# A change to a kernel

A Trainium2 kernel in raw Bass. Each change is traced through the code before it is run; then its result is given, and at the end why.

## The inputs

From the reference program:

~~~python
D_MODEL = 1024
BATCH = 1
SEQ = 512
DEPTH = 1
S5_GROUP = 16
S5_WIDTH = D_MODEL // 2
S5_GROUPS = S5_WIDTH // S5_GROUP
S5_STATE = 64
S5_DT_MIN = 0.001
S5_DT_MAX = 0.1
GLA_HEADS = 4
GLA_VAL_WIDTH = D_MODEL // 2
GLA_DV = GLA_VAL_WIDTH // GLA_HEADS
GLA_DK = GLA_DV // 2
GLA_KEY_WIDTH = GLA_HEADS * GLA_DK
GLA_GATE_RANK = 16
GLA_TAU = 16.0
GLA_CHUNK = 64
D_FF = ((8 * D_MODEL // 3 + 255) // 256) * 256
EPS = 1e-6
IN_SIZES = (S5_WIDTH, GLA_KEY_WIDTH, GLA_KEY_WIDTH, GLA_VAL_WIDTH, GLA_VAL_WIDTH,
            GLA_GATE_RANK, D_MODEL, D_MODEL)
IN_COLS = sum(IN_SIZES)
_first_inputs = first_inputs
_narrow_inputs = first_inputs
LRU_WIDTH = D_MODEL * 5 // 4
LRU_HEADS = 10
LRU_HEAD_DIM = LRU_WIDTH // LRU_HEADS
LRU_C = 8.0
LRU_CONV = 4
POOL_WIDTH = D_MODEL
POOL_WINDOWS = (2, 4, 8, 16)
POOL_GROUPS = len(POOL_WINDOWS)
POOL_GROUP_DIM = POOL_WIDTH // POOL_GROUPS
N_BRANCHES = 2
IN_WIDTH = LRU_WIDTH + POOL_WIDTH + N_BRANCHES * D_MODEL
FFN_CONV = 3
def setup_inputs(seed=0):
    out = dict(first_inputs(seed))
    for name, value in second_inputs(seed + 1).items():
        if name != "x":
            out[name + "_2"] = value
    return out
def setup_inputs(seed=0):
    import zlib
    import numpy as np
    out = dict(_drawn_inputs(seed))
    spreads = {}
    factors = {'s5_glu_b': 3.228,
     'g_mix_2': 8.0,
     'w_in_2': 8.0,
     'b_gate_2': 64.0,
     'conv_a_w_2': 64.0,
     'conv_a_b_2': 64.0,
     'wa_f_2': 64.0,
     'ba_f_2': 64.0,
     'wx_f_2': 64.0,
     'bx_f_2': 64.0,
     'lam_f_2': 64.0,
     'wa_b_2': 64.0,
     'ba_b_2': 64.0,
     'wx_b_2': 64.0,
     'bx_b_2': 64.0,
     'lam_b_2': 64.0,
     'w_pool_2': 8.0,
     'b_pool_2': 64.0,
     'pool_scale_2': 8.0,
     'p_a_2': 64.0,
     'p_b_2': 8.0,
     'w_out_2': 8.0,
     'g_ffn_2': 8.0,
     'w_up_2': 8.0,
     'conv_f_w_2': 8.0,
     'conv_f_b_2': 64.0,
     'w_down_2': 8.0}
    for name, (base, spread) in spreads.items():
        noise = np.random.default_rng([zlib.crc32(name.encode()), seed]).standard_normal(out[name].shape)
        drawn = base * np.exp(spread * noise) if base else spread * noise
        out[name] = __import__('jax').numpy.asarray(drawn.astype(out[name].dtype))
    for name, factor in factors.items():
        out[name] = (out[name] * factor).astype(out[name].dtype)
    return out
~~~

## The kernel

This version passes the check below. Parts that the changes do not touch are left out, as marked.

~~~python
import numpy as np
import concourse.bass as bass
from concourse import mybir
from contextlib import ExitStack
F32 = mybir.dt.float32
F32R = mybir.dt.float32r
U32 = mybir.dt.uint32
ALU = mybir.AluOpType
ACT = mybir.ActivationFunctionType
P = 128
S = 512
D = 1024
# ... lines 13 to 33 left out
DV, DK, CHUNK = 128, 64, 64
NCH = S // CHUNK
PAIRS = S // P
# ... lines 37 to 47 left out
EDGE = max(WINDOWS) // 2
# ... lines 49 to 57 left out
    at = head_step(h)
    return M2["wp"][0] + 1 + at // KD, at % KD
def unit_begins(i):
    at = KD * (i - M2["wp"][0] - 1)
# ... lines 62 to 75 left out
    before = [t.base + t.local for t in tallies]
# ... lines 77 to 88 left out
    before = [t.base + t.local for t in tallies]
# ... lines 90 to 101 left out
    at, out = 0, {}
# ... lines 103 to 115 left out
def build(nc, A, out):
    ctx = ExitStack()
    with ctx:
        def sem(name):
            return ctx.enter_context(nc.semaphore(name))
# ... lines 121 to 134 left out
        ut = put("ut", [P, 2, S])
# ... lines 136 to 140 left out
        causal = put("causal", [P, P])
# ... lines 142 to 198 left out
        ek = put("ek", [P, 2, S], at=at_kb(0))
        q_heads = put("q_heads", [P, 2, 2, S], at=at_kb(4))
        q_f, eq = q_heads[:, 0, :, :], q_heads[:, 1, :, :]
        k_f = put("k_f", [P, 2, S], at=at_kb(12))
        v_t = put("v_t", [P, PAIRS, 4 * DV], at=at_kb(16))
        r_f = put("r_f", [P, 4, S], at=at_kb(24))
        st = put("st", [P, 2, NCH + 1, DV], at=at_kb(32))
        decay = put("decay", [P, 2, NCH], at=at_kb(100))
        kend_t = put("kend_t", [P, PAIRS, 2, P], at=at_kb(102))
        s_t = put("s_t", [P, 2, 4, P], at=at_kb(106))
# ... lines 209 to 237 left out
        bank = [ctx.enter_context(nc.psum_tensor(f"bank{i}", [P, S], F32)) for i in range(4)]
        xb_all = ctx.enter_context(nc.psum_tensor("xb", [P, 4, S], F32))
        DB = [bank[0:2], bank[2:4]]
        XB = [xb_all[:, i, :] for i in range(4)]
# ... lines 242 to 269 left out
        roots_used = sem("roots_used")
        spread = sem("spread")
        u_ready = sem("u_ready")
        dve_step = sem("dve_step")
# ... lines 274 to 319 left out
        kend_in = sem("kend_in")
        scores_out = sem("scores_out")
        masked = sem("masked")
# ... lines 323 to 325 left out
        o_kept = sem("o_kept")
# ... lines 327 to 362 left out
        def pool_banks(nb):
            return XB[0:2], XB[2:4], DB[(nb + M2["wp"][0]) % 2], XB[0:2]
# ... lines 365 to 369 left out
        def _(sp):
# ... lines 371 to 388 left out
            def trig_to_dram():
                sp.wait_ge(trig_ready, 4)
                for m in range(4):
                    at = 2 * STEP5 * P
                    js = slice(4 * m, 4 * m + 4)
# ... lines 394 to 437 left out
            def mixer1(nb):
# ... lines 439 to 442 left out
                def table(m):
                    sp.dma_start(tab[m][:, :], tab_kept[m]).then_inc(tab_in[m], 16)
                    for i in range(4):
                        rows = slice(F5 * i, F5 * (i + 1))
                        sp.dma_start(kw5[m][rows, :, rows],
                                     taps_kept[rows, m, :].rearrange("p (d f) -> p d f", f=F5)).then_inc(tab_in[m], 16)
# ... lines 449 to 487 left out
            def first_loads(src):
                for q in range(4):
                    cols = slice(q * S, (q + 1) * S)
# ... lines 491 to 505 left out
            for t in range(2):
                tok = slice(t * S // 2, (t + 1) * S // 2)
                for k, n in STORES[t]:
                    sp.wait_ge(out_ready, KD * t + k + n)
                    sp.dma_start(out[k * P:(k + n) * P, tok].rearrange("(m p) s -> p m s", p=P), x[:, k:k + n, tok])\
# ... lines 511 to 513 left out
        def _(pool):
            steps = Tally(pool_step)
            def then(ins):
                ins.then_inc(pool_step, 1)
                pool.wait_ge(pool_step, steps.step())
# ... lines 519 to 538 left out
            then(pool.memset(causal[:, :], 1.0))
            then(pool.affine_select(out=causal[:, :], in_=causal[:, :], compare_op=ALU.is_ge, fill=0.0, base=0,
                                    pattern=[[1, P]], channel_multiplier=-1))
            pool.memset(causal[0:CHUNK, CHUNK:P], 0.0)
# ... lines 543 to 552 left out
        def _(act):
            def high(nb, it, width):
# ... lines 555 to 558 left out
                act.activation(whi[s][:, 0:width], raw[s][:, 0:width], ACT.Copy).then_inc(w_hi, 1)
# ... lines 560 to 564 left out
            def then(ins):
                ins.then_inc(act_step, 1)
                act.wait_ge(act_step, steps.step())
# ... lines 568 to 577 left out
            def turn_sines(g):
                act.wait_ge(turned, g + 1)
                act.wait_ge(trig_ready, g)
                act.activation(turn_s[:, :], ut[:, 0, :], ACT.Sin, scale=float(np.pi))
                then(act.activation(turn_c[:, :], ut[:, 0, :], ACT.Abs))
                act.activation(turn_c[:, :], turn_c[:, :], ACT.Sin, scale=-float(np.pi), bias=half_pi)
                act.activation(turn_q[:, :], turn_s[:, :], ACT.Square, scale=float(np.sqrt(2.0))).then_inc(sines, 1)
            def row_dt():
                act.wait_ge(row_in, 16)
                act.activation(lam_row[:, 2, :], lam_row[:, 2, :], ACT.Exp).then_inc(row_exp, 1)
            def row_angles():
                act.wait_ge(row_ready, 2)
                act.activation(lam_row[:, 0, :], lam_row[:, 0, :], ACT.Exp)
                act.activation(row_c[:, :], ut[:, 1, :], ACT.Sin, scale=0.5)
                then(act.activation(row_d[:, :], ut[:, 1, :], ACT.Abs))
                act.activation(row_d[:, :], row_d[:, :], ACT.Sin, scale=-0.5, bias=half_pi).then_inc(row_sines, 1)
            def keep_taps():
                act.wait_ge(taps_done, 1)
                act.activation(taps[:, :, :], XB[2], ACT.Copy).then_inc(taps_kept_in, 1)
            def mixer1(nb):
                widths = 16 * [UNIT] + 10 * [4 * 2 * P] + 4 * [UNIT]
                def bank_of(i, m):
                    return DB[(nb + i) % 2][m][:, :]
                def log_gate():
                    for m in range(2):
                        act.wait_ge(z_neg, m + 1)
                        b = VECS["gla_a_up_b"] + m
                        last = act.activation(lt[:, m, :], XB[m][:, :], ACT.Abs, bias=vec[:, b:b + 1])
                    then(last)
                    then(act.activation(lt[:, :, :], lt[:, :, :], ACT.Exp, scale=-1.0))
                    act.activation(lt[:, :, :], lt[:, :, :], ACT.Ln, bias=ones[:, 0:1]).then_inc(ln_out, 1)
                def decays():
                    act.wait_ge(bcum, 2)
                    act.wait_ge(spilled, 16 * KD)
                    act.activation(eq[:, :, :], la[:, :, :], ACT.Exp, scale=1.0 / 16)
                    act.activation(ek[:, :, :], la[:, :, :], ACT.Exp, scale=-1.0 / 16).then_inc(exps_out, 1)
                def decay_rest():
                    act.wait_ge(rest_ready, 1)
                    act.activation(lt[:, :, :], lt[:, :, :], ACT.Exp, scale=1.0 / 16).then_inc(rest_exp, 1)
                def keep_kend():
                    act.wait_ge(kend_out, 1)
                    for half in range(2):
                        act.activation(kend_t[:, 2 * half:2 * half + 2, :, :], XB[half][:, :], ACT.Copy)\
                            .then_inc(kend_in, 1)
                def keep_o(p):
# ... lines 623 to 630 stand in the diff
                def sigmoids(u):
                    act.wait_ge(gates_in, u + 1)
                    g, n = (gate_s, u) if u < 4 else (gate_g, u - 4)
                    act.activation(g[:, 2 * n:2 * n + 2, :], g[:, 2 * n:2 * n + 2, :], ACT.Sigmoid)\
                        .then_inc(gate_ready, 1)
                def gelu_z(m):
                    act.wait_ge(y5_out, m + 1)
                    act.activation(z_f[:, m, :].rearrange("p (c s) -> p s c", s=STEP5),
                                   XB[2].rearrange("p (s c) -> p s c", s=STEP5), ACT.Gelu_apprx_tanh)\
                        .then_inc(z_act, 1)
                def high_z(m):
                    act.wait_ge(o_out, PAIRS)
                    act.wait_ge(yg_ready, PAIRS)
                    act.wait_ge(z_act, m + 1)
                    act.activation(z_hi[:, m, :], z_f[:, m, :], ACT.Copy).then_inc(z_high, 1)
                def high_mix(u):
                    for m in range(2 * u, 2 * u + 2):
                        act.wait_ge(mix_sum, m + 1)
                        act.activation(mix_hi_1[:, m, :], gate_s[:, m, :], ACT.Copy).then_inc(mix_high, 1)
                def glu(u):
                    i = M1["glu"] + u
                    act.wait_ge(pe_done, nb + i + 1)
                    for m in range(2):
                        if u:
                            act.wait_ge(glu_used, m + 1)
                        b = VECS["s5_glu_b"] + 2 * u + m
                        a = act.activation(ut[:, m, :], bank_of(i, m), ACT.Sigmoid, bias=vec[:, b:b + 1])
                        a.then_inc(glu_act, 1)
                jobs = {1: [guess_roots], 2: [log_gate], 4: [decays], 7: [decay_rest],
                        M1["r"] + 2: [lambda: silu_r(0)], M1["r"] + 3: [lambda: silu_r(1)]}
                for u in range(8):
                    jobs.setdefault(M1["gs"] + u + 2, []).append(lambda u=u: sigmoids(u))
                jobs[PAIR_FIRST + 1].insert(0, keep_kend)
                for p in range(PAIRS):
                    at = jobs[PAIR_FIRST + 1 + p]
                    at.insert(len(at) - 1, lambda p=p: keep_o(p))
                    at.insert(len(at) - 1, guess_roots)
                for m, i in enumerate(DRIVE5):
                    jobs.setdefault(i + 2, []).insert(0, lambda m=m: gelu_z(m))
                for m in range(4):
                    jobs.setdefault(M1["pgla"] + m, []).append(lambda m=m: high_z(m))
                for u in range(2):
                    jobs.setdefault(M1["glu"] + u + 1, []).append(lambda u=u: glu(u))
                for u in range(4):
# ... lines 675 to 679 left out
            def mixer2(nb):
# ... lines 681 to 688 left out
                def lru_functions(h):
# ... lines 690 to 695 left out
                    for n, (name, dst) in enumerate((("ba", ut), ("bx", lru_i[:, q, :, :]))):
                        for d in range(2):
                            c = VECS[name + "_" + "fb"[d] + "_2"] + h
                            last = act.activation(dst[:, d, :], XB[2 * d + n][:, :], ACT.Tanh, scale=0.5,
# ... lines 700 to 704 left out
                    for n, func, dst, ready in ((1, ACT.Exp, lru_a, lru_exp), (0, ACT.Tanh, lru_v, lru_th)):
                        for d in range(2):
                            c = d * HEADS + h
                            last = act.activation(dst[:, q, d, :], ut[:, d, :], func, scale=lam[:, n, c:c + 1],
# ... lines 709 to 805 left out
            def final_gains():
                def gain(m, tok):
                    c = VECS["g_final_2"] + m
                    act.activation(x[:, m, tok], x[:, m, tok], ACT.Identity, scale=vec[:, c:c + 1]).then_inc(gained, 1)
                halves = [slice(t * S // 2, (t + 1) * S // 2) for t in range(2)]
                act.wait_ge(acc_ready, ACC_BEFORE_LAST + 1)
                for m in range(KD - 2):
                    gain(m, slice(0, S))
# ... lines 814 to 820 left out
            def first_high():
                act.dma_start(vec[:, 0:KD], A["vec"][:, 0:KD]).then_inc(vec_first, 16)
                act.wait_ge(vec_first, 16)
                act.activation(first_gain[:, :], vec[:, VECS["ffn1_norm"]:VECS["ffn1_norm"] + KD], ACT.Copy)\
                    .then_inc(gain_kept, 1)
                act.wait_ge(gain_kept, 1)
                for k in range(KD):
# ... lines 828 to 830 left out
                    if k % 2 == 0:
                        q = k // 2
                        cols = slice(q * S, (q + 1) * S)
                        act.wait_ge(piece_in[q], 16)
                        act.activation(whi[0][:, cols], raw[0][:, cols], ACT.Copy)\
                            .then_inc(piece_hi if q < 3 else w_hi, 1)
            def first_square(k0, k1):
                for k in range(k0, k1):
                    act.activation(first_squares[:, k, :], x[:, k, :], ACT.Square).then_inc(first_sq, 1)
# ... lines 840 to 848 left out
        def _(pe):
# ... lines 850 to 854 left out
            def first_unit():
                w = whi[0], wlo[0]
                for k in range(KD):
# ... lines 858 to 861 left out
                    cols = [slice((2 * k + m) * P, (2 * k + m + 1) * P) for m in range(2)]
# ... lines 863 to 897 left out
            def unit(nb, it, K, M, hi, lo, ready=None, between={}):
# ... lines 899 to 902 left out
                for k in range(K):
# ... lines 904 to 907 left out
                    for m in range(M):
                        at = (k * M + m) * P
                        last = product(DB[s][m][:, :], (whi[s], wlo[s]), slice(at, at + P),
# ... lines 911 to 914 left out
            def sum_squares(accs=(acc,)):
                pe.wait_ge(acc_ready, nacc.step())
                for n, a in enumerate(accs):
                    for c in range(4):
                        last = pe.matmul(XB[0][F5 * c:F5 * (c + 1), n * P:(n + 1) * P], ones[:, 0:F5],
# ... lines 920 to 922 left out
            def spread_roots(width=P, columns=False, at=0):
                pe.wait_ge(roots_made, n_made.step())
                for c in range(4):
                    row = slice(F5 * c, F5 * c + 1)
                    last = pe.matmul(xb_all[:, c, at:at + width], ones[row, :], roots[row, 0:width], start=True, stop=True)
                if columns:
                    last = pe.matmul(XB[0][:, 2 * P:2 * P + 4], roots[:, 0:P], ident[:, ::F5], start=True, stop=True)
# ... lines 930 to 936 left out
            def build_taps():
                pe.wait_ge(read_ready, STEP5 + 1)
                for j in range(T5):
                    m, rows = j // 4, slice(F5 * (j % 4), F5 * (j % 4 + 1))
                    for part in range(2):
                        last = pe.matmul(XB[2][rows, m * P:(m + 1) * P], b_in[:, part, j, :],
                                         read_all[:, 0:STEP5, part, j, :], start=part == 0, stop=part == 1)
                last.then_inc(taps_done, 1)
            def last_pair(nb, tiles):
                for t in range(2):
                    tok = slice(t * S // 2, (t + 1) * S // 2)
                    for j in range(2):
# ... lines 949 to 952 left out
                        for k in range(tiles):
# ... lines 954 to 959 left out
                            last = product(DB[s][t][:, 0:S // 2], (whi[s], wlo[s]), slice(k * P, (k + 1) * P),
                                           hhi[:, k, tok], hlo[:, k, tok], k == 0, k == tiles - 1)
                        last.then_inc(tail_out, 1)
                half_sums(1, sq, last_sq, n_sq)
                for _ in range(IDLE):
                    pe.matmul(XB[0][:, P:2 * P], ident[:, :], ident[:, :], start=True, stop=True)
                half_spread(1)
            n_sq = Tally(last_sq)
            def half_sums(t, src, ready, tally):
                pe.wait_ge(ready, tally.step())
                for c in range(2 * t, 2 * t + 2):
                    at = c if src is acc else 4 + c
                    last = pe.matmul(XB[2 * t][:, at:at + 1], src[:, c * P:(c + 1) * P], ones[:, 0:1],
                                     start=True, stop=True)
                last.then_inc(sums_out, 1)
            def half_spread(t):
                pe.wait_ge(rs_ready, n_root.step())
                for c in range(2 * t, 2 * t + 2):
                    last = pe.matmul(XB[2 * t + 1][:, c * P:(c + 1) * P],
                                     nstat[:, c:c + 1].broadcast_to([P, P]), ident[:, :], start=True, stop=True)
# ... lines 980 to 1009 left out
                        rolled(pe, KD // 2 - 1, down_turn, [])
                        last_pair(nb + KD - 2, tiles)
                    else:
                        rolled(pe, KD // 2, down_turn, [])
                    nb += KD
                    hs[0] += tiles
                us[0] += KD
            def mixer1(nb):
                def a_up():
                    pe.wait_ge(aup_in, 16)
                    pe.wait_ge(alow_ready, 1)
                    for m in range(2):
                        last = pe.matmul(XB[m][:, :], aup[:, m * P:(m + 1) * P], alow[:, :], start=True, stop=True)
                    last.then_inc(aup_out, 1)
                def a_low():
                    pe.wait_ge(low_ready, 1)
                    pe.wait_ge(roots_used, 1)
                    for r in range(2):
                        for j in range(4):
                            at = 4 * r + j
                            last = pe.matmul(XB[3][F5 * j:F5 * (j + 1), :], low_w[:, at * F5:(at + 1) * F5],
                                             x[:, at, :], start=r == 0, stop=r == 1)
                    last.then_inc(alow_out, 1)
                def v_unit(i, side):
                    s = (nb + i) % 2
                    pe.wait_ge(w_lo, nb + i + 1)
                    pe.wait_ge(evac[s], (nb + i) // 2)
                    for t in range(PAIRS):
                        dst = DB[s][t // 2][:, (t % 2) * 2 * P:(t % 2 + 1) * 2 * P]
                        tok = slice(t * P, (t + 1) * P)
                        for k in range(KD):
                            if (t * KD + k) % 4 == 0:
                                for job in side.get((t * KD + k) // 4, ()):
                                    job()
                            cols = slice(k * 2 * P, (k + 1) * 2 * P)
                            pe.matmul(dst, uhi[:, k, tok], whi[s][:, cols], start=k == 0, stop=False)
                            pe.matmul(dst, uhi[:, k, tok], wlo[s][:, cols], start=False, stop=False)
                            last = pe.matmul(dst, ulo[:, k, tok], whi[s][:, cols], start=False, stop=k == KD - 1)
                    last.then_inc(pe_done, 1)
                def turn_kend():
                    pe.wait_ge(gla_in, 1)
                    for p in range(PAIRS):
                        for g in range(2):
                            at = ((p % 2) * 2 + g) * P
                            last = pe.transpose(XB[p // 2][:, at:at + P], k_f[:, g, p * P:(p + 1) * P], ident[:, :])
# ... lines 1055 to 1073 stand in the diff
                    pe.wait_ge(kend_in, 2)
                    for c in range(2):
                        rows_t = slice(c * CHUNK, (c + 1) * CHUNK)
                        for h in range(4):
                            g, rows = head(h)
                            last = pe.matmul(XB[c][rows, g * P:(g + 1) * P],
# ... lines 1080 to 1103 stand in the diff
                    last.then_inc(sums_out, 1)
                def o_spread(p):
                    spread_roots(at=2 * P)
                def drive(m):
                    pe.wait_ge(tab_in[m], 80)
                    s = (nb + M1["s5"] + m // 2) % 2
                    pe.wait_ge(evac[s], (nb + M1["s5"] + m // 2) // 2 + 1)
                    if m == 0:
                        pe.wait_ge(z_neg, 2)
                        pe.wait_ge(ln_out, 1)
                    else:
                        pe.wait_ge(bu_read, m)
                        pe.wait_ge(z_act, m)
                    for part in range(2):
                        for s in range(STEP5):
                            at = (2 * s + part) * P
                            for i in range(4):
                                rows = slice(F5 * i, F5 * (i + 1))
                                last = pe.matmul(XB[i][:, part * C5:(part + 1) * C5], tab[m][rows, at:at + P],
                                                 s5in[m][rows, s, :], start=s == 0, stop=s == STEP5 - 1)
                    last.then_inc(bu_out, 1)
                def read_out(m):
                    pe.wait_ge(kw_ready, m + 1)
                    pe.wait_ge(bu_read, m + 1)
                    for d in range(STEP5):
                        pe.matmul(XB[2][:, d * C5:S], kw5[m][:, d, :], s5in[m][:, 0:STEP5 - d, :],
                                  start=d == 0, stop=False)
                    pe.wait_ge(state_ready, m + 1)
                    for k in range(STEP5):
                        for part in range(2):
                            for i in range(4):
                                rows = slice(F5 * i, F5 * (i + 1))
                                at = 2 * STEP5 * P + 2 * S + (2 * k + part) * P + F5 * i
                                last = pe.matmul(XB[2][rows, k * C5:(k + 1) * C5], tab[m][:, at:at + F5],
                                                 state5[m % 2][:, part, i, :], start=False,
                                                 stop=k == STEP5 - 1 and part == 1)
                    last.then_inc(y5_out, 1)
                gla_slots = (4, scores), (5, state_steps), (7, outputs), (8, o_sums), (11, o_spread)
                between = {i: {} for i in range(M1_UNITS)}
                between[0][5] = [sum_squares]
                between[0][7] = [lambda: spread_roots(columns=True)]
                between[1] = {0: [a_low], 4: [a_up]}
                for m, i in enumerate(DRIVE5):
                    between[i][1] = [lambda m=m: drive(m)]
                    between[i + 1][3] = [lambda m=m: read_out(m)]
# ... lines 1149 to 1168 left out
            for _ in range(STILL):
                pe.matmul(XB[0][:, 0:P], zeros[:, :], zeros[:, :], start=True, stop=True)
            pe.wait_ge(const_made, 1)
            def mixer2(nb):
                def head_gates(h):
# ... lines 1174 to 1180 left out
                    for n in range(4):
                        last = pe.matmul(XB[n][:, :], wg[q][:, n, :], xa[:, h, :],
                                         start=True, stop=True)
                    last.then_inc(lru_out, 1)
                def pool_unit(i):
# ... lines 1186 to 1188 left out
                    for g in range(4):
                        if g == 3:
                            pe.wait_ge(wp_read, 1)
                        for k in range(2):
                            pe.wait_ge(pooled, 2 * g + k + 1)
                            for m in range(2):
                                at = ((2 * g + k) * 2 + m) * P
                                last = product(pool_banks(nb)[g][m][:, :], (whi[s], wlo[s]), slice(at, at + P),
# ... lines 1197 to 1226 left out
        def _(dve):
            steps = Tally(dve_step)
            def then(ins):
                ins.then_inc(dve_step, 1)
                dve.wait_ge(dve_step, steps.step())
# ... lines 1232 to 1254 left out
            def root_mean(at=0, over=D):
                dve.wait_ge(sums_out, n_norm.step())
                dve.tensor_scalar(mean[:, 0:P], XB[0][:, at:at + P], 1.0 / over, EPS, ALU.mult, ALU.add)\
# ... lines 1258 to 1272 left out
            def keep_inverse(inv):
                then(dve.tensor_copy(by_chunk(inv[:, :]), xb_all[:, :, 0:P]))
            def norm_x(gain, ready):
                for k in range(KD):
                    xk = by_chunk(x[:, k, :])
                    dve.scalar_tensor_tensor(out=xk, in0=xk, scalar=col(gain, k), in1=xb_all[:, :, P:2 * P],
# ... lines 1279 to 1297 left out
            def turn(g):
                js = slice(4 * g, 4 * g + 4)
                steps_b = steps4[:, :].unsqueeze(1).broadcast_to([P, 4, C5])
                hi, lo = (v5[:, n, js].unsqueeze(2).broadcast_to([P, 4, C5]) for n in (12, 13))
                a, b = (ut[:, n, :].rearrange("p (j c) -> p j c", j=4) for n in range(2))
# ... lines 1303 to 1308 left out
            def trig(g):
                dve.wait_ge(sines, g + 1)
                js = slice(4 * g, 4 * g + 4)
# ... lines 1312 to 1317 left out
            def row_steps():
                tt, ts, stt = dve.tensor_tensor, dve.tensor_scalar, dve.scalar_tensor_tensor
                n, th = ut[:, 0, :], ut[:, 1, :]
# ... lines 1321 to 1328 left out
            def row_factors():
                tt, ts, stt = dve.tensor_tensor, dve.tensor_scalar, dve.scalar_tensor_tensor
                dve.wait_ge(row_sines, 1)
                then(tt(out=ut[:, 0, :], in0=row_c[:, :], in1=row_c[:, :], op=ALU.mult))
                stt(out=ut[:, 1, :], in0=row_c[:, :], scalar=2.0, in1=row_d[:, :], op0=ALU.mult, op1=ALU.mult)
                then(ts(ut[:, 0, :], ut[:, 0, :], -2.0, 1.0, ALU.mult, ALU.add))
                tt(out=lam_row[:, 1, :], in0=ut[:, 0, :], in1=lam_row[:, 0, :], op=ALU.mult)
                then(tt(out=lam_row[:, 2, :], in0=ut[:, 1, :], in1=lam_row[:, 0, :], op=ALU.mult))
            def drive_power(s):
# ... lines 1338 to 1342 left out
                tt(out=ut[:, 0, :], in0=im, in1=ai, op=ALU.mult)
                tt(out=drive_all[:, s, 1, :], in0=re, in1=ai, op=ALU.mult)
                then(tt(out=ut[:, 1, :], in0=im, in1=ar, op=ALU.mult))
                then(tt(out=drive_all[:, s, 0, :], in0=drive_all[:, s, 0, :], in1=ut[:, 0, :], op=ALU.subtract))
                tt(out=drive_all[:, s, 1, :], in0=drive_all[:, s, 1, :], in1=ut[:, 1, :], op=ALU.add)\
                    .then_inc(drive_ready, 1)
                dve.wait_ge(drive_ready, STEP5 - 1 - s)
            def read_power(k):
                tt = dve.tensor_tensor
                def v(n):
                    return v5[:, n, :].unsqueeze(2).broadcast_to([P, T5, F5])
                t0, t1 = (ut[:, n, :].rearrange("p (j f) -> p j f", j=T5) for n in range(2))
# ... lines 1355 to 1439 left out
            def last_pair(nb):
                tt, ts, stt = dve.tensor_tensor, dve.tensor_scalar, dve.scalar_tensor_tensor
                def add_in(t, j):
                    m, tok = KD - 2 + j, slice(t * S // 2, (t + 1) * S // 2)
                    dve.wait_ge(tail_out, 2 * t + j + 1)
                    then(tt(out=x[:, m, tok], in0=DB[(nb + j) % 2][t][:, 0:S // 2], in1=x[:, m, tok], op=ALU.add))
                    square = tt(out=sq[:, tok], in0=x[:, m, tok], in1=x[:, m, tok], op=ALU.mult)
                    if j:
                        square.then_inc(last_sq, 1)
                    else:
                        then(square)
                        tt(out=acc[:, tok], in0=acc[:, tok], in1=sq[:, tok], op=ALU.add).then_inc(acc_ready, 1)
                def part_means(t):
                    dve.wait_ge(sums_out, n_norm.step())
                    ts(nstat[:, 4 + 2 * t:6 + 2 * t], XB[2 * t][:, 2 * t:2 * t + 2], 1.0 / D, EPS, ALU.mult, ALU.add)
                def half_root(t):
                    dve.wait_ge(sums_out, n_norm.step())
                    stt(out=nstat[:, 2 * t:2 * t + 2], in0=XB[2 * t][:, 4 + 2 * t:6 + 2 * t], scalar=1.0 / D,
                        in1=nstat[:, 4 + 2 * t:6 + 2 * t], op0=ALU.mult, op1=ALU.add).then_inc(rt_ready, 1)
                def scaled(t, m0, m1):
                    tok = slice(t * S // 2, (t + 1) * S // 2)
                    xs = x[:, m0:m1, tok]
                    root = XB[2 * t + 1][:, tok].unsqueeze(1).broadcast_to([P, m1 - m0, S // 2])
# ... lines 1463 to 1482 left out
            def gained_low():
                dve.wait_ge(low_in, 16)
                gain = vec[:, VECS["mix_norm"]:VECS["mix_norm"] + KD].unsqueeze(2).broadcast_to([P, KD, F5])
# ... lines 1486 to 1586 left out
            def mixer2(nb):
# ... lines 1588 to 1600 left out
                def conv_in(u):
                    i = M2["ua"][u]
                    done(i)
                    for m in range(2):
                        ins = tt(out=ut[:, m, :], in0=bank_of(i, m), in1=inv_late[:, :], op=ALU.mult)
                    freed(i, ins)
                    for m in range(2):
                        n = 2 * u + m
                        src, dst = ut[:, m, :], xa[:, n, :]
# ... lines 1610 to 1617 left out
                def windows(g):
# ... lines 1619 to 1623 left out
                    for m, src in enumerate((win[0], win_odd)):
# ... lines 1625 to 1633 left out
                        sums, tok = now[:, EDGE:EDGE + S], src[:, EDGE:EDGE + S]
                        then(stt(out=mean, in0=sums, scalar=1.0 / WINDOWS[g], in1=tok, op0=ALU.mult,
                                 op1=ALU.subtract))
                        for side, at in ((0, 0), (1, S - EDGE)):
# ... lines 1638 to 1640 left out
                            then(tt(out=part, in0=part, in1=tok[:, at:at + EDGE], op=ALU.subtract))
# ... lines 1642 to 1676 left out
                def lru_variance(h):
# ... lines 1678 to 1685 left out
                    then(stt(out=i, in0=i, scalar=1.0, in1=xa[:, h:h + 1, :].broadcast_to([P, 2, S]),
                             op0=ALU.add, op1=ALU.mult))
                def lru_scans(h):
# ... lines 1689 to 1693 left out
                    for d, way in ((0, slice(None)), (1, slice(None, None, -1))):
# ... lines 1695 to 1721 left out
                def two_roots():
                    dve.engine_nop().then_inc(acc_ready, 1)
                    dve.wait_ge(sums_out, n_norm.step())
                    then(ts(mean[:, P:2 * P], XB[0][:, 0:P], 1.0 / D, EPS, ALU.mult, ALU.add))
                    then(ts(mean[:, 0:P], mean[:, P:2 * P], EPS, None, ALU.mult))
                    stt(out=mean[:, 0:P], in0=XB[0][:, P:2 * P], scalar=1.0 / D, in1=mean[:, 0:P],
# ... lines 1728 to 1766 left out
            def mixer1(nb):
# ... lines 1768 to 1782 left out
                                   op0=ALU.mult, op1=ALU.mult) if scale else \
                            tt(out=dst[:, m, :], in0=bank_of(i, m), in1=inv_first[:, :], op=ALU.mult)
                    freed(i, last)
                def state_inputs(u):
                    i = M1["s5"] + u
                    done(i)
                    for m in range(2):
                        last = tt(out=s5in[2 * u + m][:, :, :].rearrange("p s c -> p c s"),
                                  in0=bank_of(i, m).rearrange("p (c s) -> p c s", s=STEP5),
                                  in1=inv_first[:, :].rearrange("p (c s) -> p c s", s=STEP5), op=ALU.mult)
                    freed(i, last)
                def direct(m):
                    dve.wait_ge(tab_in[m], 80)
                    stt(out=kw5[m][:, 0, :], in0=ident[:, :], scalar=col("s5_d", m), in1=kw5[m][:, 0, :],
                        op0=ALU.mult, op1=ALU.add).then_inc(kw_ready, 1)
                def values(u):
                    i = M1["v"] + u
                    done(i)
                    if u == 0:
                        dve.wait_ge(y5_out, 1)
                    for t in range(PAIRS):
                        last = ts(v_t[:, t, u * 2 * P:(u + 1) * 2 * P],
                                  bank_of(i, t // 2)[:, (t % 2) * 2 * P:(t % 2 + 1) * 2 * P],
                                  nstat[:, t:t + 1], None, ALU.mult)
                    freed(i, last)
                def gate_r(u):
                    i = M1["r"] + u
                    done(i)
                    tt(out=r_f[:, 2 * u, :], in0=bank_of(i, 0), in1=inv_first[:, :], op=ALU.mult)
                    freed(i, tt(out=r_f[:, 2 * u + 1, :], in0=bank_of(i, 1), in1=inv_first[:, :], op=ALU.mult))
                    dve.engine_nop().then_inc(r_in, 1)
                def gates(u):
                    i = M1["gs"] + u
                    g, n = (gate_s, u) if u < 4 else (gate_g, u - 4)
                    done(i)
                    dve.wait_ge(y5_out, 4)
                    tt(out=g[:, 2 * n, :], in0=bank_of(i, 0), in1=inv_first[:, :], op=ALU.mult)
                    freed(i, tt(out=g[:, 2 * n + 1, :], in0=bank_of(i, 1), in1=inv_first[:, :], op=ALU.mult))
                    dve.engine_nop().then_inc(gates_in, 1)
                def gated_r(u):
                    dve.wait_ge(r_ready, u + 1)
                    for m in (2 * u, 2 * u + 1):
                        last = ts(r_f[:, m, :], r_f[:, m, :], col("gla_out_norm", m), None, ALU.mult)
                    then(last)
                def mask(p):
# ... lines 1828 to 1834 stand in the diff
                    for c in range(2):
                        n = 2 * p + c
                        for g in range(2):
                            last = stt(out=st[:, g, n + 1, :], in0=st[:, g, n, :], scalar=decay[:, g, n:n + 1],
                                       in1=XB[c][:, g * P:(g + 1) * P],
                                       op0=ALU.mult, op1=ALU.add)
                        if c == 0:
                            then(last)
                    last.then_inc(state_in, 1)
                    dve.wait_ge(state_in, p + 1)
                def pair_out(p):
                    dve.wait_ge(spread, n_spread.step())
                    tok = slice(p * P, (p + 1) * P)
                    tt(out=by_chunk(sq[:, :]), in0=by_chunk(ut[:, 0, :]), in1=xb_all[:, :, 2 * P:3 * P],
                       op=ALU.mult).then_inc(roots_used, 1)
                    dve.wait_ge(roots_used, 2 + p)
                    y = sq[:, :].rearrange("p (h q) -> p h q", h=4)
                    then(tt(out=y, in0=y, in1=r_f[:, :, tok], op=ALU.mult))
                    then(dve.tensor_copy(yg_hi[:, :, tok], y))
                    tt(out=yg_lo[:, :, tok], in0=y, in1=yg_hi[:, :, tok].bitcast(F32), op=ALU.subtract)\
                        .then_inc(yg_ready, 1)
                    dve.wait_ge(yg_ready, p + 1)
                def state_tiles(m):
                    at = 2 * STEP5 * P
                    cos = tab[m][:, at:at + S].rearrange("p (i c) -> p i c", i=4)
                    sin = tab[m][:, at + S:at + 2 * S].rearrange("p (i c) -> p i c", i=4)
                    re, im = xb_all[:, :, 0:C5], xb_all[:, :, C5:2 * C5]
                    wr, wi = rot5[:, 0, :, :], rot5[:, 1, :, :]
                    t = [r.rearrange("p (i c) -> p i c", i=4) for r in (sq[:, :], acc[:, :], ut[:, 0, :], ut[:, 1, :])]
                    dve.wait_ge(tab_in[m], 80)
                    dve.wait_ge(bu_out, m + 1)
                    tt(out=wr, in0=re, in1=cos, op=ALU.mult)
                    tt(out=t[0], in0=im, in1=sin, op=ALU.mult)
                    tt(out=wi, in0=im, in1=cos, op=ALU.mult)
                    tt(out=t[1], in0=re, in1=sin, op=ALU.mult).then_inc(bu_read, 1)
                    dve.wait_ge(bu_read, m + 1)
                    tt(out=wr, in0=wr, in1=t[0], op=ALU.add)
                    then(tt(out=wi, in0=wi, in1=t[1], op=ALU.subtract))
                    for i in range(4):
                        mag = v5[:, 0, 4 * m + i:4 * m + i + 1].broadcast_to([P, C5])
                        for part in range(2):
                            w = rot5[:, part, i, :]
                            last = dve.tensor_tensor_scan(w, mag, w, 0.0, ALU.mult, ALU.add)
                    then(last)
                    if m >= 2:
# ... lines 1880 to 1900 left out
                def glu(u):
                    i = M1["glu"] + u
                    for m in range(2):
                        n = 2 * u + m
                        dve.wait_ge(glu_act, n + 1)
                        tt(out=sq[:, :], in0=z_f[:, n, :], in1=ut[:, m, :], op=ALU.mult).then_inc(glu_used, 1)
# ... lines 1907 to 1935 left out
                    freed(i, ins)
                    for n in range(2):
                        square_in(m + n)
                        prepare(gain_of("ffn2_norm"), m + n)
                root()
                keep_inverse(inv_first)
                dve.tensor_copy(nstat[:, 0:4], XB[0][:, 2 * P:2 * P + 4]).then_inc(roots_used, 1)
                dve.wait_ge(alow_out, 1)
                dve.wait_ge(read_out, 16 * 4)
                dve.wait_ge(taps_out, 16)
                tt(out=alow[:, :], in0=XB[3], in1=inv_first[:, :], op=ALU.mult).then_inc(alow_ready, 1)
                dve.memset(state5[0][:, :, :, 0:1], 0.0)
                dve.memset(state5[1][:, :, :, 0:1], 0.0)
                state_inputs(0)
                dve.wait_ge(aup_out, 1)
                for m in range(2):
                    ts(la[:, m, :], XB[m], col("gla_a_up_b", m), 0.0, ALU.add, ALU.min).then_inc(z_neg, 1)
                then(dve.memset(first_of_chunk[:, :], 1.0))
                then(dve.memset(first_of_chunk[:, ::CHUNK], 0.0))
                direct(0)
                state_inputs(1)
                dve.wait_ge(ln_out, 1)
                then(tt(out=la[:, :, :], in0=la[:, :, :], in1=lt[:, :, :], op=ALU.subtract))
                for m in range(2):
                    dve.tensor_tensor_scan(la[:, m, :], first_of_chunk[:, :], la[:, m, :], 0.0, ALU.mult, ALU.add)\
                       .then_inc(bcum, 1)
                state_tiles(0)
                copy_out(M1["k"], k_f)
                direct(1)
                copy_out(M1["q"], q_f, DK ** -0.5)
                state_tiles(1)
                values(0)
                direct(2)
                dve.wait_ge(exps_out, 1)
                la4 = la[:, :, :].rearrange("p m (n c) -> p m n c", c=CHUNK)
                for m in range(2):
                    last = tt(out=lt[:, m, :].rearrange("p (n c) -> p n c", c=CHUNK),
                              in0=la4[:, m, :, CHUNK - 1:CHUNK].broadcast_to([P, NCH, CHUNK]),
                              in1=la4[:, m, :, :], op=ALU.subtract)
                last.then_inc(rest_ready, 1)
                dve.tensor_copy(decay[:, :, :], eq[:, :, CHUNK - 1::CHUNK])
                then(tt(out=ek[:, :, :], in0=k_f[:, :, :], in1=ek[:, :, :], op=ALU.mult))
                values(1)
                state_tiles(2)
# ... lines 1980 to 1988 stand in the diff
                tt(out=k_f[:, :, :], in0=k_f[:, :, :], in1=lt[:, :, :], op=ALU.mult).then_inc(gla_in, 1)
                gates(0)
                then(dve.memset(st[:, :, 0, :], 0.0))
                gated_r(0)
                gated_r(1)
                for p in range(PAIRS):
                    if p:
                        pair_out(p - 1)
                    mask(p)
                    states(p)
                    gates(p + 1)
                    root_mean(2 * P, DV)
                    newton()
                gates(5)
                pair_out(PAIRS - 1)
                gates(6)
                gates(7)
                for u in range(4):
                    z_low(u)
                    attention_branch(u)
                glu(0)
                glu(1)
                for u in range(4):
                    merge(u)
                then(dve.memset(acc[:, :], 0.0))
                dve.wait_ge(x_back, 16 * KD)
                for u in range(4):
                    residual(M1["wout"] + u, 2 * u)
            dve.memset(zeros[:, :], 0.0).then_inc(still, 1)
            then(dve.memset(acc[:, :], 0.0))
            dve.wait_ge(vec_first, 16)
            for k in range(KD):
                dve.wait_ge(first_hi, k + 1)
                dve.scalar_tensor_tensor(out=ulo[:, k, :], in0=x[:, k, :], scalar=vec[:, VECS["ffn1_norm"] + k:
                                                                                      VECS["ffn1_norm"] + k + 1],
                                         in1=uhi[:, k, :].bitcast(F32), op0=ALU.mult, op1=ALU.subtract)\
                    .then_inc(u_ready, 1)
                if k % 2 == 0:
                    q = k // 2
                    cols = slice(q * S, (q + 1) * S)
                    dve.wait_ge(*((piece_hi, q + 1) if q < 3 else (w_hi, 1)))
                    dve.tensor_tensor(out=wlo[0][:, cols], in0=raw[0][:, cols], in1=whi[0][:, cols].bitcast(F32),
                                      op=ALU.subtract).then_inc(piece_lo if q < 3 else w_lo, 1)
            for k in range(KD):
# ... lines 2033 to 2071 left out
def state_rows_of(w):
    t = w.reshape(4, 4, P, F5) if w.ndim == 3 else np.broadcast_to(w.reshape(4, 4, P, 1), (4, 4, P, F5))
# ... lines 2074 to 2101 left out
    at = np.cumsum([0, 512, 256, 256, 512, 512, 16, D, D])
# ... lines 2103 to 2139 left out
~~~

## The check

Each version is built for the chip and then run in the instruction-level simulator with its race detector on. The run must end, and the outputs must be finite and agree with the reference within bounds. A version can fail by a data race, a semaphore race, a deadlock, NaN or inf, wrong values, a read of memory that it has not written, or a refusal by the build. The simulator fills memory that was never written with NaN and refuses most reads of bytes that still belong to an earlier tile. The race detector takes semaphore waits and drains, with what follows from them, as order. Queue order serves between TensorE's matmuls and transposes, except in the row-tile case below; on another engine it does not order a compute instruction's write after an earlier compute instruction's read, whatever the distance. It also counts as data races, when nothing orders them, two engines on one PSUM bank and 32-partition quadrant, reads included; two matmuls from different row tiles of one tiling mode into one bank and quadrant; and two Pool instructions in which different Q7 cores both read or both write the same 16 partitions, the cores being counted from each operand's start partition. A wait on an engine's compute instruction covers its earlier compute instructions. Most reads of SBUF or PSUM bytes last written under another tensor's name are refused, padding included.

## Change 1, to the kernel above

~~~diff
--- before.py
+++ after.py
@@ -623,8 +623,10 @@
                     act.wait_ge(o_out, p + 1)
                     if p:
                         act.wait_ge(yg_ready, p)
-                    act.activation(ut[:, 0, :], XB[3][:, :], ACT.Copy)
-                    act.activation(ut[:, 1, :], XB[3][:, :], ACT.Square).then_inc(o_kept, 1)
+                    o = xb_all[:, 2:4, 0:2 * P].rearrange("p odd (g q) -> p odd g q", g=2)
+                    kept, squared = (ut[:, i, :].rearrange("p (g odd q) -> p odd g q", g=2, odd=2) for i in range(2))
+                    act.activation(kept, o, ACT.Copy)
+                    act.activation(squared, o, ACT.Square).then_inc(o_kept, 1)
                 def silu_r(u):
                     act.wait_ge(r_in, u + 1)
                     act.activation(r_f[:, 2 * u:2 * u + 2, :], r_f[:, 2 * u:2 * u + 2, :], ACT.Silu).then_inc(r_ready, 1)
@@ -1055,19 +1057,17 @@
                     last.then_inc(kend_out, 1)
                 def head(h):
                     return h // 2, slice(DK * (h % 2), DK * (h % 2) + DK)
-                def q_of(h):
-                    return eq if h % 2 else q_f
                 def scores(p):
                     pe.wait_ge(gla_in, 1)
                     if p:
                         pe.wait_ge(masked, p)
-                        pe.wait_ge(roots_used, 1 + p)
                     else:
+                        pe.wait_ge(kend_in, 2)
                         pe.wait_ge(z_act, 4)
                     tok = slice(p * P, (p + 1) * P)
                     for h in range(4):
                         g, rows = head(h)
-                        last = pe.matmul(XB[2][:, h * P:(h + 1) * P], ek[:, g, tok], q_of(h)[:, g, tok],
+                        last = pe.matmul(XB[h][:, 3 * P:4 * P], ek[rows, g, tok], eq[rows, g, tok],
                                          start=True, stop=True)
                     last.then_inc(scores_out, 1)
                 def state_steps(p):
@@ -1080,24 +1080,33 @@
                                              kend_t[rows_t, p, g, rows], v_t[rows_t, p, h * DV:(h + 1) * DV],
                                              start=True, stop=True)
                     last.then_inc(dstate_out, 1)
+                def o_cell(h, c):
+                    at = h // 2 * P + c * CHUNK
+                    return XB[2 + h % 2][:, at:at + CHUNK]
                 def outputs(p):
                     pe.wait_ge(masked, p + 1)
                     pe.wait_ge(state_in, p + 1)
                     if p:
                         pe.wait_ge(o_kept, p)
-                    o = XB[3].rearrange("p (h q) -> p h q", h=4)
-                    for h in range(4):
-                        pe.matmul(o[:, h, :], v_t[:, p, h * DV:(h + 1) * DV], s_t[:, p % 2, h, :],
-                                  start=h == 0, stop=False)
+                    for g in range(2):
+                        for c0 in range(2):
+                            for odd in range(2):
+                                h, c = 2 * g + odd, (c0 + odd) % 2
+                                keys = slice(c * CHUNK, (c + 1) * CHUNK)
+                                pe.matmul(o_cell(h, c), v_t[keys, p, h * DV:(h + 1) * DV],
+                                          s_t[keys, p % 2, h, keys], start=g == c0 == 0, stop=False)
                     for g in range(2):
                         for c in range(2):
                             tok = slice(p * P + c * CHUNK, p * P + (c + 1) * CHUNK)
-                            last = pe.matmul(o[:, 2 * g:2 * g + 2, c * CHUNK:(c + 1) * CHUNK],
-                                             st[:, g, 2 * p + c, :], q_heads[:, :, g, tok],
-                                             start=False, stop=g == c == 1)
+                            for h in (2 * g, 2 * g + 1):
+                                rows = head(h)[1]
+                                last = pe.matmul(o_cell(h, c), st[rows, g, 2 * p + c, :], eq[rows, g, tok],
+                                                 start=False, stop=g == c == 1)
                     last.then_inc(o_out, 1)
                 def o_sums(p):
                     pe.wait_ge(o_kept, p + 1)
+                    if p:
+                        pe.wait_ge(roots_used, 1 + p)
                     for h in range(4):
                         last = pe.matmul(XB[0][F5 * h:F5 * (h + 1), 2 * P:3 * P], ones[:, 0:F5],
                                          ut[:, 1, h * P:(h + 1) * P], start=True, stop=True)
@@ -1828,7 +1837,7 @@
                     dve.wait_ge(scores_out, p + 1)
                     then(dve.memset(s_t[:, p % 2, :, :], 0.0))
                     dve.copy_predicated(s_t[:, p % 2, :, :], causal[:, :].bitcast(U32).unsqueeze(1)
-                                        .broadcast_to([P, 4, P]), XB[2][:, :].rearrange("p (h q) -> p h q", h=4))\
+                                        .broadcast_to([P, 4, P]), xb_all[:, :, 3 * P:4 * P])\
                        .then_inc(masked, 1)
                 def states(p):
                     dve.wait_ge(dstate_out, p + 1)
@@ -1980,9 +1989,6 @@
                 gate_r(0)
                 direct(3)
                 then(tt(out=eq[:, :, :], in0=q_f[:, :, :], in1=eq[:, :, :], op=ALU.mult))
-                dve.memset(q_f[DK:P, :, :], 0.0)
-                then(dve.tensor_copy(q_f[0:DK, :, :], eq[0:DK, :, :]))
-                dve.memset(eq[0:DK, :, :], 0.0)
                 gate_r(1)
                 state_tiles(3)
                 dve.wait_ge(rest_exp, 1)
~~~

### Trace

1. The diff, hunk by hunk.
- `keep_o` (ScalarE): reads `xb_all[:, 2:4, 0:256]` (XB[2], XB[3]) in place of XB[3], with permuted views of `ut`.
- `q_of` is removed. `scores`: drops `roots_used`, adds `kend_in >= 2` at p=0, writes `XB[h][:, 384:512]`, with operands cut to `rows` (64 partitions).
- `o_cell` and `outputs`: head h goes to XB[2 + h%2]; 64-row matmuls; `start` only when `g == c0 == 0`.
- `o_sums`: gains `roots_used >= 1+p`.
- `mask` (VectorE): reads `xb_all[:, :, 384:512]`, all four XB banks.
- Three VectorE instructions that split `q_f`/`eq` by head are removed, with one `then`.

2. Row tiles in `scores`. h=0,2 use rows 0:64; h=1,3 use rows 64:128. Each head has its own bank XB[h], so no two row tiles share a bank. `eq` now keeps all heads, and the row slice picks the head. `eq` and `ek` are written before the instruction that increments `gla_in`, which `scores` waits on. The removed `then` separated VectorE accesses to `eq`; the retained `then(tt(out=eq...))` waits on the one remaining write. This place closes.

3. Row tiles in the first loop of `outputs`. The Trainium skill (TensorE: Matmul & The Clock Gate) states that a tile's row comes from the partition where the operands start. Here that is `keys`, c·64. For g=0:
- c0=0, odd=0: h=0, c=0, XB[2] cols 0:64, row tile 0, start.
- c0=0, odd=1: h=1, c=1, XB[3] cols 64:128, row tile 64, start.
- c0=1, odd=0: h=0, c=1, XB[2] cols 64:128, row tile 64.
- c0=1, odd=1: h=1, c=0, XB[3] cols 0:64, row tile 0.

g=1 repeats this at cols 128:256. Every output has 128 columns of `v_t` as its partitions, so all four quadrants are written.

4. Do two row tiles meet in one bank? The first and third matmuls both write XB[2] in all four quadrants, from row tiles 0 and 64, both 64 rows by 128 columns, so in one tiling mode. The second and fourth do the same in XB[3]. Between them stands one other matmul and no `wait_ge`, no drain, and no `then_inc` that TensorE waits on; the only increment is `last.then_inc(o_out, 1)` after both loops. The check states that queue order does not serve across row tiles and counts such a pair as a data race. The Trainium skill (PSUM — Partial Sum Buffer) states that different row tiles cannot use one bank at once, that software must synchronise them, and that disjoint columns do not help. The bank alternates with `odd`, which separates neighbours only. The second loop adds a further pair: h=0 writes XB[2] from rows 0:64, while the last XB[2] write of the first loop (h=2, c=1) came from rows 64:128. This is a data race at p=0, on every schedule.

5. Accumulation flags. XB[2] and XB[3] each get one `start`, on the first matmul into the bank. The other cells find their bits cleared and overwrite; the second loop adds onto set bits. The start clears bits over cols 384:512 but not data, and `masked >= p+1` has already been waited on. The values per cell are the intra-chunk term plus `st[rows, g, 2p+c]` times `eq[rows]`. The off-chunk blocks of `s_t` are skipped: `causal` zeroes the upper-right block and the triangle zeroes the lower-left. The arithmetic holds.

6. `keep_o` layout. `o` is indexed (odd, g, q), and `ut` is laid out as (g, odd, q), so the column is (2g+odd)·128 + q = h·128 + q, as `o_sums` and `pair_out` expect. All 256 columns of both banks are written by `outputs`. `o_out >= p+1` orders the read.

7. `scores(p)` against VectorE readers of XB, p ≥ 1. It now writes XB[0] and XB[1], and its wait on `roots_used` is gone. By slot, TensorE runs scores(4), state_steps(5), outputs(7), o_sums(8), o_spread(11).
- `states(p-1)` reads XB[0:2]; `outputs(p-1)` waited for `state_in >= p`, which covers it.
- `root_mean` reads XB[0]; `o_spread(p-1)` waited on `roots_made`, which presumably follows it. The lines of `newton` are left out.
- `keep_o(p-1)` reads XB[2:4]; `o_sums(p-1)` waited for `o_kept >= p`, which covers it.
- `pair_out(p-1)` reads `xb_all[:, :, 256:384]`, all four banks, after `spread`, and increments `roots_used` to 1+p. For p=1, `scores(1)` waits `gla_in >= 1` and `masked >= 1`, the latter raised by `mask(0)`, which precedes `pair_out(0)` on VectorE. Nothing in `scores(1)` covers `pair_out(0)`. Columns 384:512 and 256:384 are disjoint, but bank and quadrant are shared, and the check counts two engines there as a race.

Whether `scores(1)` is issued after `o_spread(0)` depends on the lines that place `gla_slots`, which are left out. If it were issued before, no printed wait would put it after `root_mean` or `pair_out(0)` either. This is a second data race, later than that of step 4.

8. `mask(p)` against other engines. It now reads all four banks after `scores_out >= p+1`. `state_steps(p)` follows `scores(p)` on TensorE and writes XB[0], XB[1]. The printed wait in `state_steps` is `kend_in >= 2`; the diff shows `def state_steps(p):` followed directly by lines outside the hunk. `kend_in >= 2` is its only wait. Neither `masked` nor any later VectorE semaphore is waited on, so at p=0 the VectorE read in `mask(0)` of XB[0] and XB[1] and the TensorE writes of `state_steps(0)` (cols 0:256, all quadrants over h) are unordered. This bank conflict comes at slot 5, ahead of `outputs(0)` at slot 7.

9. ScalarE at p=0. `keep_kend` reads XB[0], XB[1]; the new `kend_in >= 2` in `scores(0)` covers it, and `z_act >= 4` covers the last `gelu_z` read of XB[2].

10. Deadlock. `o_sums(1)` waits `roots_used >= 2`, raised in `pair_out(0)`, which needs only `o_spread(0)`, earlier on TensorE. For p=3 it needs 4, from `pair_out(2)`. `kend_in` comes from `keep_kend` after `kend_out`; `state_steps(0)` already waited for it one slot later, and the placement of `turn_kend` relative to `scores(0)` is left out. No cycle appears in the printed lines.

11. Legality. Operands start at partition 0 or 64 on both sides in `scores` and in both loops of `outputs`. The ScalarE views have three free dimensions. No space grows.

12. Weighing. The values, layout and flags check out. Three bank conflicts stand: `mask(0)` against `state_steps(0)` on XB[0:2] (step 8), the two row tiles in XB[2] and XB[3] within `outputs(0)` (step 4, fully printed and present on every schedule), and `scores(1)` against `pair_out(0)` (step 7). All are of one class, so the run is expected to stop on a data race during the first pair.

Verdict before the run: it fails with a data race (chance of passing: 4 in 100).

### Result

The version failed with a data race.

~~~text
PsumBankConflict: PSUM bank conflict (core 0): DVE READ(xb) and the earlier PE WRITE(xb) both use PSUM bank 4, partitions 0-31, and nothing orders them: the earlier instruction is PE instruction #2546 and engine DVE is only synchronized with PE instructions through #2537.
Prior Instruction I-4087 :  PE Matmult out=[dt.float32@xb_set+128:[[2048, 64], [1, 128]]] in=[dt.float32@v_t_127_set+256:[[2048, 64], [1, 128]], dt.float32@kend_t_131_set+128:[[1024, 64], [1, 64]]] start_tensor_calc=True stop_tensor_calc=True tile_size=(64, 64) tile_position=(0, 0) 
Current Instruction I-9537 : DVE CopyPredicated wait:S[dve_step]>=202 out=[dt.float32@s_t_132_set:[[1024, 128], [1, 512]]] in=[dt.uint32@causal_60_set:[[128, 128], [0, 4], [1, 128]], dt.float32@xb_set+384:[[2048, 128], [512, 4], [1, 128]]]  update:S[masked]++1
~~~

## Trying a fix

Step 8 found this: PE #2546 is `state_steps(0)` at h=2, c=0, writing `xb_set+128` in bank 4, while the DVE `CopyPredicated` of `mask(0)` is ordered only through #2537. `state_steps` needs a `masked` wait; steps 4 and 7 need whole-row `s_t` products and `roots_used` in `scores`.

~~~diff
--- before.py
+++ after.py
@@ -1062,4 +1062,5 @@
                     if p:
                         pe.wait_ge(masked, p)
+                        pe.wait_ge(roots_used, 1 + p)
                     else:
                         pe.wait_ge(kend_in, 2)
@@ -1072,4 +1073,5 @@
                     last.then_inc(scores_out, 1)
                 def state_steps(p):
+                    pe.wait_ge(masked, p + 1)
                     pe.wait_ge(kend_in, 2)
                     for c in range(2):
@@ -1089,11 +1091,7 @@
                     if p:
                         pe.wait_ge(o_kept, p)
-                    for g in range(2):
-                        for c0 in range(2):
-                            for odd in range(2):
-                                h, c = 2 * g + odd, (c0 + odd) % 2
-                                keys = slice(c * CHUNK, (c + 1) * CHUNK)
-                                pe.matmul(o_cell(h, c), v_t[keys, p, h * DV:(h + 1) * DV],
-                                          s_t[keys, p % 2, h, keys], start=g == c0 == 0, stop=False)
+                    for h in range(4):
+                        pe.matmul(XB[2 + h % 2][:, h // 2 * P:(h // 2 + 1) * P], v_t[:, p, h * DV:(h + 1) * DV],
+                                  s_t[:, p % 2, h, :], start=h < 2, stop=False)
                     for g in range(2):
                         for c in range(2):
~~~

`masked >= p+1` puts both XB[0:2] writes after the mask's read, and `roots_used >= 1+p` covers `pair_out(p-1)`. With 128-row first products, each output bank sees one 64-row tile, h%2. `mask(p)` needs only `scores_out` from the slot before, so no cycle is visible; the original `outputs` needed it in likely the same unit. Two risks remain: the switch from 128-row to 64-row tiles inside a bank, and left-out lines. Both seem small. Chance of passing: 86 in 100.

The patched version passed the check.

The pass confirms the three edits together; none was tested alone, and no chip ran them. It is a cure that gives up the overlap of `state_steps(p)` with `mask(p)` and the chunk-cut first products. "`mask(p)` needs only `scores_out`" leaves out VectorE's queue at p=0: `gates(0)` and both calls of `gated_r` stand between the increment of `gla_in` and `mask(0)`, and the unit that `gates(0)` waits for is placed by left-out lines. From p=1 the new wait in `scores(p)` already covers `pair_out(p - 1)`. "Need whole-row `s_t` products" is too strong: waits between row tiles would also serve. "Likely the same unit" guessed at left-out lines. The wait on `roots_used` in `o_sums` is now redundant.

## Why change 1 failed

The deciding rule stands in the check and in the Trainium skill (PSUM — Partial Sum Buffer): two engines must not use one bank and quadrant at once, even on disjoint columns. That page reports error 1004 and wrong reads, so a chip is harmed when the two overlap (not run). Before the change, `mask` read only XB[2], which `state_steps` never writes, so the missing wait did no harm.

The trace in hindsight. Step 8 decided the run, and its reading of the waits holds: the diff's old-side lines put `def state_steps(p):` at 1073, and `pe.wait_ge(kend_in, 2)` follows it directly.

The faults of steps 4 and 7 were not reached in the failing run. The patched version has neither, but no run shows either by itself. Steps 7 and 10 rested in part on left-out lines (`newton`, placement of `gla_slots` and `turn_kend`).

To carry over. When a PSUM result moves into spare columns of other banks, list every access to those banks by another engine that may run beside the producer's writes or beside the reader's read, and find what orders each pair; disjoint columns give no protection within a bank and quadrant.
